# A change to a kernel

A Trainium2 kernel in raw Bass. Each change is traced through the code before it is run; then its result is given, and at the end why.

## The inputs

From the reference program:

~~~python
D_MODEL = 1024
BATCH = 1
SEQ = 256
DEPTH = 1
DEC_BATCH = 1
DEC_SEQ = 64
PAST_LEN = 512
CHUNK = 64
Q_BLOCK = 128
FOX_HD = 64
FOX_HEADS = (D_MODEL // 2) // FOX_HD
FOX_W = FOX_HEADS * FOX_HD
DIFF_HD = 64
DIFF_HEADS = (D_MODEL // 2) // (2 * DIFF_HD)
DIFF_W = DIFF_HEADS * 2 * DIFF_HD
MIX_WIDTH = FOX_W + DIFF_W
OFF_FQ = 0
OFF_FK = OFF_FQ + FOX_W
OFF_FV = OFF_FK + FOX_W
OFF_FF = OFF_FV + FOX_W
OFF_DQ = OFF_FF + FOX_HEADS
OFF_DK = OFF_DQ + DIFF_W
OFF_DV = OFF_DK + DIFF_W
IN_COLS = OFF_DV + DIFF_W
NUM_BUCKETS = 32
MAX_DISTANCE = 128
N_EXPERTS = 32
TOP_K = 4
D_FF = D_MODEL
SWIGLU_LIMIT = 7.0
SWIGLU_ALPHA = 1.702
PLE_DIM = 256
NORM_EPS = 1e-6
SUBLN_EPS = 1e-5
NEG_INF = -1e30
FORGET_BIAS_INIT = 2.0
kernel_name = "fox_diff_hybrid_moe_stream_step"
_drawn_inputs = setup_inputs
def setup_inputs(seed: int = 0) -> dict:
    key = jax.random.key(seed)
    ks = iter(jax.random.split(key, 40))
    f32 = jnp.float32
    def nrm(shape, scale=1.0):
        return jax.random.normal(next(ks), shape, f32) * scale
    inp = {}
    inp["x_prompt"] = nrm((BATCH, SEQ, D_MODEL))
    inp["x_sample"] = nrm((DEC_BATCH, DEC_SEQ, D_MODEL))
    inp["p_prompt"] = nrm((DEPTH, BATCH, SEQ, PLE_DIM))
    inp["p_sample"] = nrm((DEPTH, DEC_BATCH, DEC_SEQ, PLE_DIM))
    inp["cache_fox_k"] = nrm((DEPTH, DEC_BATCH, PAST_LEN, FOX_HEADS, FOX_HD))
    inp["cache_fox_v"] = nrm((DEPTH, DEC_BATCH, PAST_LEN, FOX_HEADS, FOX_HD))
    inp["cache_fox_logf"] = jax.nn.log_sigmoid(FORGET_BIAS_INIT + nrm((DEPTH, DEC_BATCH, PAST_LEN, FOX_HEADS)))
    inp["cache_diff_k"] = nrm((DEPTH, DEC_BATCH, PAST_LEN, DIFF_HEADS, 2, DIFF_HD))
    inp["cache_diff_v"] = nrm((DEPTH, DEC_BATCH, PAST_LEN, DIFF_HEADS, 2 * DIFF_HD))
    inp["g_mix"] = 1.0 + nrm((DEPTH, D_MODEL), 0.02)
    inp["w_in"] = nrm((DEPTH, D_MODEL, IN_COLS), D_MODEL ** -0.5)
    inp["b_forget"] = FORGET_BIAS_INIT + nrm((DEPTH, FOX_HEADS), 0.1)
    inp["diff_lambda"] = nrm((DEPTH, 4, DIFF_HD), 0.1)
    inp["diff_subln_g"] = 1.0 + nrm((DEPTH, 2 * DIFF_HD), 0.02)
    inp["rel_bias_table"] = nrm((NUM_BUCKETS, DIFF_HEADS), 0.1)
    inp["w_o"] = nrm((DEPTH, MIX_WIDTH, D_MODEL), MIX_WIDTH ** -0.5)
    inp["g_ffn"] = 1.0 + nrm((DEPTH, D_MODEL), 0.02)
    inp["w_router"] = nrm((DEPTH, D_MODEL, N_EXPERTS), D_MODEL ** -0.5)
    inp["b_router"] = nrm((DEPTH, N_EXPERTS), 0.01)
    inp["w_gate"] = nrm((DEPTH, N_EXPERTS, D_MODEL, D_FF), D_MODEL ** -0.5)
    inp["b_gate"] = nrm((DEPTH, N_EXPERTS, D_FF), 0.01)
    inp["w_up"] = nrm((DEPTH, N_EXPERTS, D_MODEL, D_FF), D_MODEL ** -0.5)
    inp["b_up"] = nrm((DEPTH, N_EXPERTS, D_FF), 0.01)
    inp["w_down"] = nrm((DEPTH, N_EXPERTS, D_FF, D_MODEL), D_FF ** -0.5)
    inp["b_down"] = nrm((DEPTH, N_EXPERTS, D_MODEL), 0.01)
    inp["g_ple"] = 1.0 + nrm((DEPTH, D_MODEL), 0.02)
    inp["w_ple_gate"] = nrm((DEPTH, D_MODEL, D_MODEL), D_MODEL ** -0.5)
    inp["w_ple_proj"] = nrm((DEPTH, PLE_DIM, D_MODEL), PLE_DIM ** -0.5)
    inp["g_final"] = 1.0 + nrm((D_MODEL,), 0.02)
    return inp
def setup_inputs(seed=0):
    import zlib
    import numpy as np
    out = dict(_drawn_inputs(seed))
    spreads = {}
    factors = {'b_gate': 8.0, 'b_up': 8.0, 'b_down': 8.0, 'g_ple': 44.966, 'g_final': 7.454}
    for name, (base, spread) in spreads.items():
        noise = np.random.default_rng([zlib.crc32(name.encode()), seed]).standard_normal(out[name].shape)
        drawn = base * np.exp(spread * noise) if base else spread * noise
        out[name] = jnp.asarray(drawn.astype(out[name].dtype))
    for name, factor in factors.items():
        out[name] = (out[name] * factor).astype(out[name].dtype)
    return out
~~~

## The kernel

This version passes the check below. Parts that the changes do not touch are left out, as marked.

~~~python
from contextlib import ExitStack
import itertools
import math
import numpy as np
import concourse.bass as bass
from concourse import mybir
F32 = mybir.dt.float32
BF16 = mybir.dt.bfloat16
I32 = mybir.dt.int32
U32 = mybir.dt.uint32
ALU = mybir.AluOpType
ACT = mybir.ActivationFunctionType
AXX = mybir.AxisListType.X
P = 128
D = 1024
DC = D // P
SEQ, DEC, PAST = 256, 64, 512
NTOK = SEQ + DEC
ROWS = [128, 128, 64]
COL = [64, 192, 0]
NT = 3
FH, HD = 8, 64
DH = 4
GW = 512
# ... lines 25 to 30 left out
NE, TOPK = 32, 4
LIMIT, ALPHA = 7.0, 1.702
NB, MAXD = 32, 128
KEYS = PAST + NTOK
SLOTS = 64
RUNS = NTOK // SLOTS
# ... lines 37 to 43 stand in the diff
CHUNK_SLOTS = 8
SC = [(0, 128), (128, 384), (384, 960)]
SW = 960
BC = [(512, 640), (384, 640), (0, 576)]
BW = 640
def t5_ranges():
    nb, me = NB // 2, NB // 4
    rels = list(range(-(PAST + P - 1), P))
    out = []
    for rel in rels:
        n = abs(rel)
        nf = np.float32(max(n, me))
        large = me + int(np.float32(np.log(nf / np.float32(me)) / np.float32(math.log(MAXD / me))) * np.float32(nb - me))
        b = (nb if rel > 0 else 0) + (n if n < me else min(large, nb - 1))
        if out and out[-1][0] == b:
            out[-1][2] = rel
        else:
            out.append([b, rel, rel])
    return out, rels[0]
def build(nc, A, O):
    ctx = ExitStack()
    with ctx:
        def sb(name, shape, dt=F32):
            return ctx.enter_context(nc.sbuf_tensor(name, shape, dt))
        def sem(name):
            return ctx.enter_context(nc.semaphore(name))
        ps = ctx.enter_context(nc.psum_tensor("ps", [P, 8, 512], F32))
        psf = ps[:, :, :].rearrange("p b n -> p (b n)")
        ring = sb("ring", [P, RING, DC * 512])
        early = sb("early", [P, 2, DC * 512])
        X = sb("X", [P, NT, D])
        H = sb("H", [P, NT, D])
        hT = sb("hT", [P, DC, NTOK])
        area = sb("area", [P, 9216])
# ... lines 78 to 97 left out
        def cut(n):
            nonlocal a
            a += n
            return area[:, a - n:a]
        tokT = cut(GW).rearrange("p (c n s) -> p c n s", c=QC, n=2)
        actT = cut(GW).rearrange("p (c n s) -> p c n s", c=QC, n=2)
        tok_rows, gate, sig, up, act, yrow = [cut(GW) for _ in range(6)]
        past_rows = a
        bias32 = area[0:3 * NE, 0:3 * D]
        bparts = cut(3 * D // 2)[0:3 * NE, :].bitcast(BF16).rearrange("p (r n) -> p r n", r=3)
        sel = cut(SLOTS // 2)[0:3 * NE, :].bitcast(BF16)
        ident_e = cut(NE)[0:3 * NE, :]
# ... lines 110 to 118 stand in the diff
        mask = masks[:, TOPK - 1]
        first = cut(COLS)
        mask4 = cut(NT * P).rearrange("p (t n) -> p t n", t=NT)
        pair_of = cut(P)
        thr = cut(1)
        eid = cut(1)
        need = cut(1)
# ... lines 126 to 130 left out
        ident = sb("ident", [P, P])
# ... lines 132 to 148 left out
        mx = sb("mx", [P, 16, NT])
        rs = sb("rs", [P, 16, NT])
        ri = sb("ri", [P, 16, NT])
        cc = sb("cc", [P, DH, NT])
        lam = sb("lam", [P, 4])
# ... lines 154 to 165 stand in the diff
        bvec = ring[0:DH, 2, 3072:3840]
        zvec = ring[0:DH, 1, 0:768]
        squares_of = ring[:, 2, 3072:4096].rearrange("p (t n) -> p t n", t=2)
        chunks = ring[:, 3:5, :].rearrange("p b n -> p (b n)")
        wv = piece(0)
        wout = [piece(3), piece(4)]
        wple = early[:, :, :].rearrange("p b n -> p (b n)").rearrange("p (c n) -> p c n", c=DC)
        ple = ring[:, 0, 0:NT * D].rearrange("p (t n) -> p t n", t=NT)
        wproj = ring[:, 2, 0:2048].rearrange("p (c n) -> p c n", c=2)
        pT = ring[:, 2, 2048:2688].rearrange("p (c n) -> p c n", c=2)
# ... lines 176 to 183 stand in the diff
        x_in, g_in, small_in, kc_in, vc_in, ff_in, tab_in = [sem(n) for n in ("x_in", "g_in", "small_in", "kc_in", "vc_in", "ff_in", "tab_in")]
        bias_in, bias_part, bias_rest, rel_out, rel_rows, rel_in, out_dma = [sem(n) for n in ("bias_in", "bias_part", "bias_rest", "rel_out", "rel_rows", "rel_in", "out_dma")]
        wqk = [sem(f"wqk{i}") for i in range(CHUNK_SLOTS)]
        wv_in, wout_in = sem("wv_in"), sem("wout_in")
        consts = sem("consts")
        logs_out, logs_in = sem("logs_out"), [sem("logs_in0"), sem("logs_in1")]
        dve_seq, act_seq, pool_seq = sem("dve_seq"), sem("act_seq"), sem("pool_seq")
        sumsq, rstd_ok, rows_ok = sem("sumsq"), sem("rstd_ok"), sem("rows_ok")
        gT_ps, gT_sb = sem("gT_ps"), sem("gT_sb")
        hT_ps, hT_sb = sem("hT_ps"), sem("hT_sb")
        kc_ps, kc_sb = sem("kc_ps"), sem("kc_sb")
        ff_ps, zabs, lse, lf_ok = sem("ff_ps"), sem("zabs"), sem("lse"), sem("lf_ok")
        ct_ps, ct_sb = sem("ct_ps"), sem("ct_sb")
        u_ps, u_sb = sem("u_ps"), sem("u_sb")
        kr_ps, kr_sb = sem("kr_ps"), sem("kr_sb")
        s_ps, s_sb, exp_ok, prob_ok = sem("s_ps"), sem("s_sb"), sem("exp_ok"), sem("prob_ok")
        pt_ps, pt_sb, o_ps, o_sb = sem("pt_ps"), sem("pt_sb"), sem("o_ps"), sem("o_sb")
        sub_ss, sub_rstd, mixed_ok = sem("sub_ss"), sem("sub_rstd"), sem("mixed_ok")
        wo_ps, x1_ok = sem("wo_ps"), sem("x1_ok")
# ... lines 203 to 218 stand in the diff
        OFF = {(1, "q"): OFF_D, (1, "k"): OFF_D + GW, (1, "v"): OFF_D + 2 * GW, (0, "q"): 0, (0, "k"): GW, (0, "v"): 2 * GW}
        PRODUCTS = [(1, "q", 0), (1, "k", 0),
                    (1, "q", 1), (1, "k", 1), (1, "v", 0), (1, "v", 1), (1, "v", 2),
                    (1, "q", 2), (1, "k", 2),
# ... lines 223 to 231 left out
        CHUNKS = [i for i, (x, kind, m) in enumerate(PRODUCTS) if kind != "v"]
# ... lines 233 to 254 left out
        def lin(i, m, a=0):
            reg, c = i
            return c * m + a if reg is None else reg * m + (c * m + a)
        def item(i, d=0):
            return (i[0], i[1] + d)
        def gate_bank(t):
# ... lines 261 to 268 stand in the diff
        def _(sp):
            sp.dma_start(X[:, 0:2, :], A["x_prompt"][0].rearrange("(t p) n -> p t n", p=P)).then_inc(x_in, 16)
            sp.dma_start(X[0:DEC, 2, :], A["x_sample"][0]).then_inc(x_in, 16)
            for x, n in enumerate(("cache_fox_k", "cache_diff_k")):
# ... lines 273 to 275 left out
            def load_chunk(k):
                x, kind, m = PRODUCTS[CHUNKS[k]]
                o = OFF[x, kind] + m * P
                sp.dma_start(chunk(k), w_in[:, :, o:o + P]).then_inc(wqk[k % CHUNK_SLOTS], 16)
            def load_values(x):
                sp.dma_start(wv, w_in[:, :, OFF[x, "v"]:OFF[x, "v"] + GW]).then_inc(wv_in, 16)
# ... lines 282 to 288 left out
            def load(e, s):
                src = wexp[s // 2][bass.ds(e, 1), s % 2].rearrange("a p c n -> (a p) c n") if not isinstance(e, int) else wexp[s // 2][e, s % 2]
                sp.dma_start(ring[:, s, :].rearrange("p (c n) -> p c n", c=QC), src).then_inc(wst[s], 16)
            def wait_used(i, s):
                sp.wait_ge(piece_used, lin(i, PPI, s + 1))
            def load_logs(h):
                if h >= 2:
                    sp.wait_ge(s_sb, 2 * DH + h - 1)
                sp.dma_start(logs[:, h % 2, :], cscr[h:h + 1, :].to_broadcast([P, KEYS])).then_inc(logs_in[h % 2], 16)
# ... lines 298 to 310 left out
            for h in range(2):
                sp.dma_start(wout[h], w_o[:, :, h * GW:(h + 1) * GW]).then_inc(wout_in, 16)
# ... lines 313 to 318 left out
            for r, nm in enumerate(("b_gate", "b_up", "b_down")):
                for k in range(3):
                    sp.dma_start(bias32[k * NE:(k + 1) * NE, r * D:(r + 1) * D], A[nm][0]).then_inc(bias_in, 16)
# ... lines 322 to 329 left out
            sp.wait_ge(items_ok, 1)
            n1 = sp.value_load(cnti[0:1, 0:1], min_val=NE - 1, max_val=ITEMS - 1)
# ... lines 332 to 336 left out
            wait_used((n1, 0), 2)
            sp.dma_start(wproj, A["w_ple_proj"][0].rearrange("(c p) n -> p c n", p=P)).then_inc(tail_in[1], 16)
            wait_used((n1, 0), 3)
            sp.dma_start(prow[:, 0:2, :], A["p_prompt"][0, 0].rearrange("(t p) n -> p t n", p=P)).then_inc(tail_in[2], 16)
            sp.dma_start(prow[0:DEC, 2, :], A["p_sample"][0, 0]).then_inc(tail_in[2], 16)
            sp.dma_start(gfin, A["g_final"].rearrange("(a n) -> a n", a=1).to_broadcast([P, D])).then_inc(tail_in[2], 16)
            sp.wait_ge(rows_ok, 3 * NT + 2)
            sp.dma_start(O["y_prompt"][0].rearrange("(t p) n -> p t n", p=P), H[:, 0:2, :]).then_inc(y_out, 16)
            sp.wait_ge(rows_ok, 4 * NT)
            sp.dma_start(O["y_sample"][0], H[0:DEC, 2, :]).then_inc(y_out, 16)
            sp.wait_ge(y_out, 32)
        @block.gpsimd
        def _(pool):
            g = nc.gpsimd
            n = 0
            def link(ins):
                nonlocal n
                n += 1
                ins.then_inc(pool_seq, 1)
                pool.wait_ge(pool_seq, n)
# ... lines 357 to 360 left out
            tri(ident[:, :], 0, P, ALU.is_equal, 0.0).then_inc(consts, 1)
# ... lines 362 to 369 left out
            g.memset(ones[:, :], 1.0).then_inc(consts, 1)
            def power(tile, width, scale, eps, src_sem, src_n, dst_sem):
                pool.wait_ge(src_sem, src_n)
                link(g.tensor_scalar(tile, tile, scale, eps, ALU.mult, ALU.add))
                g.tensor_tensor(tile, tile, half[0:tile.shape[0], 0:width], ALU.pow).then_inc(dst_sem, 1)
            def norm_power(k, t):
                power(ss[0:ROWS[t], k, t:t + 1], 1, 1.0 / D, EPS, sumsq, NT * k + t + 1, rstd_ok)
            pool.wait_ge(consts, 2)
            for t in range(NT):
                norm_power(0, t)
# ... lines 380 to 388 stand in the diff
            pool.wait_ge(rel_out, 16)
            g.dma_start(rscr.rearrange("h p n -> p h n")[:, :, 0:768], rvec.unsqueeze(0).to_broadcast([P, DH, 768])).then_inc(rel_rows, 16)
            pool.wait_ge(rel_rows, 16)
            skew = bass.AP(rscr.tensor, P - 1, [[768, P], [769 * P, DH], [1, BW]])
# ... lines 393 to 407 left out
            for k in (2, 1):
                pool.wait_ge(bias_part, 3 - k)
                v = bias32[0:k * NE, :]
                g.tensor_tensor(v, v, bparts[0:k * NE, :, :].rearrange("p r n -> p (r n)"), ALU.subtract).then_inc(bias_rest, 1)
# ... lines 412 to 418 stand in the diff
                rr = slice(NE * j, NE * (j + 1))
# ... lines 420 to 447 stand in the diff
        @block.scalar
        def _(act_e):
            s = nc.scalar
            n = 0
            def link(ins):
                nonlocal n
                n += 1
                ins.then_inc(act_seq, 1)
                act_e.wait_ge(act_seq, n)
# ... lines 457 to 460 left out
            def squares(k, t):
                r = ROWS[t]
                s.activation(H[0:r, t, :], X[0:r, t, :], ACT.Square, accum_out=ss[0:r, k, t:t + 1]).then_inc(sumsq, 1)
            def evac_T(k, gi):
                for c in range(DC):
                    act_e.wait_ge(hT_ps, DC * k + c + 1)
                    s.activation(hT[:, c, :], ps[:, c, 0:NTOK], ACT.Copy, scale=gT[:, 8 * gi + c:8 * gi + c + 1]).then_inc(hT_sb, 1)
            act_e.wait_ge(x_in, 32)
            for t in range(NT):
                squares(0, t)
            s.dma_start(bf[:, :], A["b_forget"].to_broadcast([P, FH])).then_inc(small_in, 16)
            s.dma_start(dlam, A["diff_lambda"].rearrange("a b c -> a (b c)").to_broadcast([P, 4 * HD])).then_inc(small_in, 16)
            s.dma_start(subg[:, :], A["diff_subln_g"].to_broadcast([P, P])).then_inc(small_in, 16)
            s.dma_start(br[:, :], A["b_router"].to_broadcast([P, NE])).then_inc(small_in, 16)
            s.dma_start(gE[:, :, :], A["g_ffn"][0].rearrange("(h p c) -> p h c", h=2, c=QC)).then_inc(small_in, 16)
            s.dma_start(wr[:, :, :], A["w_router"][0].rearrange("(c p) n -> p c n", p=P)).then_inc(small_in, 16)
            act_e.wait_ge(gT_sb, 1)
            evac_T(0, 0)
            act_e.wait_ge(zabs, 1)
            act_e.wait_ge(consts, 2)
            link(s.activation(z[:, 2, :], z[:, 1, :], ACT.Exp, scale=-1.0))
            s.activation(z[:, 3, :], z[:, 2, :], ACT.Ln, bias=ones[:, 0:1]).then_inc(lse, 1)
            def evac_product(i):
                x, kind, m = PRODUCTS[i]
                act_e.wait_ge(u_ps, i + 1)
# ... lines 486 to 498 left out
            act_e.wait_ge(zabs, 2)
            s.activation(lam[:, 2:4], lam[:, 0:2], ACT.Exp).then_inc(lse, 1)
            def evac_PT(i):
                act_e.wait_ge(pt_ps, i + 1)
                if i >= 2:
                    act_e.wait_ge(o_ps, i - 1)
                s.activation(PTs[:, i % 2, 0:384], ps[:, 4, 0:384], ACT.Copy)
                s.activation(PTs[:, i % 2, 384:640], ps[:, 5, 0:256], ACT.Copy)
                s.activation(PTs[0:64, i % 2, 640:704], ps[0:64, 5, 256:320], ACT.Copy).then_inc(pt_sb, 1)
            def evac_O(i):
                act_e.wait_ge(o_ps, i + 1)
# ... lines 510 to 516 left out
            def exponents(u):
                act_e.wait_ge(s_sb, u + 1)
# ... lines 519 to 541 left out
            for j, c in enumerate((4, 5, 6, 7, 0, 1, 2, 3)):
                act_e.wait_ge(hT_ps, DC + j + 1)
                s.activation(hT[:, c, :], ps[:, c, 0:NTOK], ACT.Copy).then_inc(hT_sb, 1)
            parts = bparts.rearrange("p r n -> p (r n)")
            act_e.wait_ge(bias_in, 16 * 9)
            s.activation(parts, bias32, ACT.Copy).then_inc(bias_part, 1)
            for k in (2, 1):
                act_e.wait_ge(bias_rest, 3 - k)
                s.activation(parts[0:k * NE, :], bias32[0:k * NE, :], ACT.Copy).then_inc(bias_part, 1)
            for t in range(NT):
                act_e.wait_ge(x1_ok, 2 * (t + 1))
                squares(1, t)
# ... lines 554 to 571 stand in the diff
            trip(FIRST)
            act_e.wait_ge(items_ok, 1)
            n1 = act_e.value_load(cnti[0:1, 0:1], min_val=NE - 1, max_val=ITEMS - 1)
            with act_e.Fori(0, n1) as j:
                trip((j, 1))
            act_e.wait_ge(pT_ps, 1)
            s.activation(pT, psf[:, 0:1024].rearrange("p (c n) -> p c n", c=2)[:, :, 0:NTOK], ACT.Copy).then_inc(pT_sb, 1)
            for t in range(NT):
                r = ROWS[t]
                act_e.wait_ge(pj_ps, t + 1)
                s.activation(ple[0:r, t, :], psf[0:r, ple_bank(t) * 512:(ple_bank(t) + 2) * 512], ACT.Copy).then_inc(pj_sb, 1)
            act_e.wait_ge(x2_ok, 1)
            squares(2, 0)
            def evac_tile(t):
                r = ROWS[t]
                act_e.wait_ge(hT_ps, 2 * DC + t + 1)
                for c in range(DC):
                    ins = s.activation(hT[:, c, COL[t]:COL[t] + r], ps[:, 4 + c // 4, (c % 4) * P:(c % 4) * P + r],
                                       ACT.Copy, scale=gT[:, 16 + c:17 + c])
                ins.then_inc(hT_sb, 1)
            evac_tile(0)
            for t in range(1, NT):
                act_e.wait_ge(x2_ok, t + 1)
                squares(2, t)
            for t in range(NT):
                r = ROWS[t]
                for h in range(2):
                    act_e.wait_ge(gt_ps, 2 * t + h + 1)
                    src = ps[0:r, gate_bank(t) + h, :] if t < 2 else down(ps[:, gate_bank(t), :], h)
                    s.activation(tsig[0:r, h * GW:(h + 1) * GW], src, ACT.Sigmoid).then_inc(tg_ok, 1)
                    if h == 0 and t + 1 < NT:
                        evac_tile(t + 1)
                act_e.wait_ge(x3_ok, t + 1)
                squares(3, t)
        @block.tensor
        def _(pe):
            T = nc.tensor
            def mm(out, lhsT, rhs, first, last):
                return T.matmul(out, lhsT, rhs, start=first, stop=last)
            pe.wait_ge(consts, 1)
            pe.wait_ge(g_in, 16 * 3)
            T.transpose(ps[:, 7, 0:24], grow[:, :], ident[0:24, 0:24]).then_inc(gT_ps, 1)
# ... lines 614 to 636 left out
            def cumsums():
                pe.wait_ge(lf_ok, 1)
                pe.wait_ge(consts, 2)
# ... lines 640 to 653 left out
                mm(ps[0:DEC, 6, q + 2 * FH:q + 3 * FH], upto[0:DEC, 0:DEC], LF[0:DEC, 2, :], False, True).then_inc(ct_ps, 1)
            def project(i):
                x, kind, m = PRODUCTS[i]
# ... lines 657 to 679 left out
            def scores(p):
# ... lines 681 to 685 left out
                for t in range(NT):
                    lo, hi = SC[t]
# ... lines 688 to 708 left out
            def values(i):
# ... lines 710 to 722 left out
                mm(ps[0:DEC, b, 2 * P:2 * P + w], PT[0:DEC, 640:704], vnew[x][0:DEC, 2, c0:c0 + w], False, True).then_inc(o_ps, 1)
# ... lines 724 to 803 left out
            for t in range(NT):
                r = ROWS[t]
                last = mm(ps[:, 7, NT * NE:NT * NE + 1], mask4[0:r, t, :], ones[0:r, 0:1], t == 0, t == NT - 1)
            last.then_inc(pos_ps, 1)
            def gather(i):
                pe.wait_ge(pick_ok, lin(i, 1, 1))
# ... lines 810 to 821 stand in the diff
                return last
            def tokens(i):
                pe.wait_ge(rows_sb, lin(i, 1, 1))
                columns_of(tok_rows, TOK_BANK).then_inc(tokT_ps, 1)
            def bias(r, b):
                for n in range(2):
                    mm(down(ps[:, b, :], n), sel, bparts[:, r, n * GW:(n + 1) * GW], True, False)
            def product(i, s, stat, b):
                pe.wait_ge(wst[s], lin(i, 16, 16))
                w = ring[:, s, :].rearrange("p (c n) -> p c n", c=QC)
                for c in range(QC):
                    for n in range(2):
                        last = mm(down(ps[:, b, :], n), stat[:, c, s % 2, :], w[:, c, n * GW:(n + 1) * GW], False, s % 2 == 1 and c == QC - 1)
                last.then_inc(piece_used, 1)
            def trip(i):
                pe.wait_ge(tok_ok, lin(i, 1, 1))
                pe.wait_ge(sel_ok, lin(i, 1, 1))
                bias(0, G_BANK)
# ... lines 840 to 855 stand in the diff
                product(i, 5, actT, Y_BANK)
            def tables():
                pe.wait_ge(pair_ok, 1)
                mm(ps[0:1, TAB_BANK, 128:128 + EXTRA], eid, pairs, True, True)
                mm(ps[:, TAB_BANK, 160:160 + EXTRA], pair_of, pairs, True, True).then_inc(table_ps, 1)
            gather(FIRST)
            pe.wait_ge(need_ok, 1)
            mm(ps[:, TAB_BANK, 100:101], below[:, :], need, True, True)
            mm(ps[0:1, TAB_BANK, 101:102], need, ones[:, 0:1], True, True).then_inc(rank_ps, 1)
# ... lines 865 to 867 left out
            pe.wait_ge(items_ok, 1)
            n1 = pe.value_load(cnti[0:1, 0:1], min_val=NE - 1, max_val=ITEMS - 1)
# ... lines 870 to 880 left out
            def tile_to_T(t):
                r = ROWS[t]
                pe.wait_ge(rows_ok, 2 * NT + t + 1)
                for c in range(DC):
                    last = T.transpose(ps[:, 4 + c // 4, (c % 4) * P:(c % 4) * P + r], H[0:r, t, c * P:(c + 1) * P], ident[0:r, 0:r])
                last.then_inc(hT_ps, 1)
            def project_ple(t):
                r = ROWS[t]
                if t == 2:
                    pe.wait_ge(pj_sb, 1)
                for h in range(2):
# ... lines 892 to 902 stand in the diff
                pe.wait_ge(hT_sb, 2 * DC + t + 1)
                if t == 2:
                    for c in range(DC):
                        for h in range(2):
                            last = mm(down(ps[:, gate_bank(t), :], h), hT[:, c, 0:DEC], wple[:, c, h * GW:(h + 1) * GW], c == 0, c == DC - 1)
                            if c == DC - 1:
                                last.then_inc(gt_ps, 1)
                    continue
                for h in range(2):
                    for c in range(DC):
                        last = mm(ps[0:r, gate_bank(t) + h, :], hT[:, c, COL[t]:COL[t] + r], wple[:, c, h * GW:(h + 1) * GW], c == 0, c == DC - 1)
                    last.then_inc(gt_ps, 1)
                    if h == 0 and t + 1 < NT:
                        tile_to_T(t + 1)
        @block.vector
        def _(dve):
            V = nc.vector
            n = 0
            def link(ins):
                nonlocal n
                n += 1
                ins.then_inc(dve_seq, 1)
                dve.wait_ge(dve_seq, n)
# ... lines 926 to 945 left out
            V.scalar_tensor_tensor(z[:, 1, :], z[:, 0, :], -1.0, z[:, 0, :], ALU.mult, ALU.max).then_inc(zabs, 1)
            dve.wait_ge(lse, 1)
            V.scalar_tensor_tensor(LF[:, :, :].rearrange("p t h -> p (t h)"), z[:, 0, :], 0.0, z[:, 3, :], ALU.min, ALU.subtract).then_inc(lf_ok, 1)
# ... lines 949 to 951 left out
            V.tensor_reduce(lam[:, 0:2], dlam.rearrange("p (a n) -> p a n", a=2)[:, :, 0:64], AXX, ALU.add).then_inc(zabs, 1)
# ... lines 953 to 956 left out
            V.tensor_copy(cq[0:DEC, 2, :], ps[0:DEC, 6, NTOK + 2 * FH:NTOK + 3 * FH]).then_inc(ct_sb, 1)
# ... lines 958 to 1023 left out
            for p in range(PAIRS):
# ... lines 1025 to 1028 left out
                if p == 5:
                    dve.wait_ge(o_sb, DH)
                    for t in range(NT):
# ... lines 1032 to 1034 left out
                        for hh in range(DH):
                            v = H[0:r, t, GW + hh * P:GW + (hh + 1) * P]
                            ins = V.scalar_tensor_tensor(squares_of[0:r, t % 2, hh * P:(hh + 1) * P], v, 1.0, v, ALU.mult, ALU.mult,
                                                         accum_out=ssd[0:r, t, hh:hh + 1])
# ... lines 1039 to 1048 left out
            def add_out(t, h):
# ... lines 1050 to 1052 left out
                V.tensor_tensor(X[0:r, t, h * GW:(h + 1) * GW], src, X[0:r, t, h * GW:(h + 1) * GW], ALU.add).then_inc(x1_ok, 1)
            def normed_T(t):
                r = ROWS[t]
                dve.wait_ge(hn_ps, t + 1)
                V.tensor_tensor(hT[:, :, COL[t]:COL[t] + r], psf[:, 6 * 512:8 * 512].rearrange("p (c n) -> p c n", n=P)[:, :, 0:r],
                                gT[:, 8:16].unsqueeze(2).to_broadcast([P, DC, r]), ALU.mult).then_inc(hn_sb, 1)
            def route(t):
# ... lines 1060 to 1065 left out
                V.tensor_scalar(wsum[0:r, 0, t:t + 1], top[0:r, t, 0:1], -1.0, None, ALU.mult).then_inc(top_ok, 1)
                link(V.tensor_scalar(masks[0:r, 0, t, :], iota_e[0:r, :], topf[0:r, t, 0:1], None, ALU.is_equal))
                for k in range(1, TOPK):
                    ins = V.scalar_tensor_tensor(masks[0:r, k, t, :], iota_e[0:r, :], topf[0:r, t, k:k + 1], masks[0:r, k - 1, t, :], ALU.is_equal, ALU.add)
                    link(ins)
                V.tensor_copy(mask4[0:r, t, :].rearrange("p (j n) -> p j n", n=NE),
                              mask[0:r, t, :].unsqueeze(1).to_broadcast([r, RUNS - 1, NE])).then_inc(mask_ok, 1)
            dve.wait_ge(consts, 3)
            for k in range(3):
# ... lines 1075 to 1081 stand in the diff
            add_out(1, 0)
            normed_T(0)
            add_out(1, 1)
            scaled_rows(1, 1).then_inc(rows_ok, 1)
            route(0)
# ... lines 1087 to 1095 left out
            for t in range(NT):
                r = ROWS[t]
                ins = V.scalar_tensor_tensor(posm[0:r, t, 0:NE], ps[0:r, 7, t * NE:(t + 1) * NE], 1.0, mask[0:r, t, :], ALU.add, ALU.mult)
            link(ins)
            for t in range(NT):
# ... lines 1101 to 1125 stand in the diff
                V.tensor_tensor(tokT, ps[:, TOK_BANK, :].rearrange("p (c n s) -> p c n s", c=QC, n=2), g, ALU.mult).then_inc(tok_ok, 1)
# ... lines 1127 to 1166 stand in the diff
            n0 = n
            with dve.Fori(0, n1) as j:
                trip((j, 1))
            cnt_tail = 0
            def tlink(ins):
                nonlocal cnt_tail
# ... lines 1173 to 1192 stand in the diff
                r = ROWS[t]
                dve.wait_ge(pj_sb, t + 1)
                for h in range(2):
                    dve.wait_ge(tg_ok, 2 * t + h + 1)
                    c = slice(h * GW, (h + 1) * GW)
                    tlink(V.tensor_tensor(tsig[0:r, c], ple[0:r, t, c], tsig[0:r, c], ALU.mult))
# ... lines 1199 to 1221 left out
    arrays, ins, outs = {}, {}, {}
# ... lines 1223 to 1225 left out
        ins[name] = nc.dram_tensor("in_" + name, arr.shape, F32, kind="ExternalInput").ap()
# ... lines 1227 to 1237 left out
~~~

## The check

Each version is built for the chip and then run in the instruction-level simulator with its race detector on. The run must end, and the outputs must be finite and agree with the reference within bounds. A version can fail by a data race, a semaphore race, a deadlock, NaN or inf, wrong values, a read of memory that it has not written, or a refusal by the build. The simulator fills memory that was never written with NaN and refuses most reads of bytes that still belong to an earlier tile.

## Change 1, to the kernel above

~~~diff
--- before.py
+++ after.py
@@ -37,7 +37,6 @@
 EXTRA = NTOK * TOPK // (SLOTS + 1) + 1
 ITEMS = NE + EXTRA
 COLS = ITEMS + 2
-FAR = 4096
 RING = 6
 PPI = 6
 QC = 4
@@ -110,9 +109,9 @@
         pick = cut(NT * SLOTS).rearrange("p (t n) -> p t n", t=NT)
         iota_s = cut(SLOTS)
         posm = cut(NT * NE).rearrange("p (t n) -> p t n", t=NT)
-        slotv = cut(NT * NE).rearrange("p (t n) -> p t n", t=NT)
-        place = cut(NT * NE).rearrange("p (t n) -> p t n", t=NT)
-        slotc = cut(NT)
+        comb = cut(NT * NE).rearrange("p (t n) -> p t n", t=NT)
+        pickw = cut(NT * P).rearrange("p (t n s) -> p t n s", t=NT, n=2)
+        wT = cut(NTOK)
         iota_e = cut(NE)
         L = cut(NT * NE).rearrange("p (t n) -> p t n", t=NT)
         masks = cut(TOPK * NT * NE).rearrange("p (k t n) -> p k t n", k=TOPK, t=NT)
@@ -154,12 +153,7 @@
         top = sb("top", [P, NT, 8])
         topi = sb("topi", [P, NT, 8], U32)
         topf = sb("topf", [P, NT, 8])
-        w4 = sb("w4", [P, NT, TOPK])
         wsum = sb("wsum", [P, 4, NT])
-        tok4 = sb("tok4", [P, NT])
-        rowtab = sb("rowtab", [P, COLS], U32)
-        rowi = sb("rowi", [P, 1], U32)
-        far = sb("far", [P, 1])
         gE = sb("gE", [P, 2, QC])
         itemtab = sb("itemtab", [1, COLS], I32)
         cnti = sb("cnti", [1, 1], I32)
@@ -176,8 +170,6 @@
         prow = ring[:, 3, 0:768].rearrange("p (t n) -> p t n", t=NT)
         gfin = ring[:, 3, 768:1792]
         tsig = ring[:, 3, 1792:2816]
-        Yg = [v.rearrange("p (k n) -> p k n", n=D) for v in (ring[:, 4, :], ring[:, 5, :], area[:, 0:TOPK * D])]
-        yscr = nc.dram_tensor("expert_rows", [NTOK * TOPK * 2, GW], F32, kind="Internal").ap()
         cscr = nc.dram_tensor("running_logs", [FH, KEYS], F32, kind="Internal").ap()
         rvec = nc.dram_tensor("rel_vector", [DH, 768], F32, kind="Internal").ap()
         rscr = nc.dram_tensor("rel_by_distance", [DH, P, 769], F32, kind="Internal").ap()
@@ -203,16 +195,16 @@
         hn_ps, hn_sb = sem("hn_ps"), sem("hn_sb")
         lg_ps, mask_ok, pos_ps, top_ok, w_exp = sem("lg_ps"), sem("mask_ok"), sem("pos_ps"), sem("top_ok"), sem("w_exp")
         y_out = sem("y_out")
-        items_ok, scatter_turn = sem("items_ok"), sem("scatter_turn")
+        items_ok = sem("items_ok")
         wst = [sem(f"wst{i}") for i in range(RING)]
         piece_used = sem("piece_used")
-        pick_ok, sel_ok, rows_ps, rows_sb, rownum_ok = [sem(n) for n in ("pick_ok", "sel_ok", "rows_ps", "rows_sb", "rownum_ok")]
+        pick_ok, sel_ok, rows_ps, rows_sb = [sem(n) for n in ("pick_ok", "sel_ok", "rows_ps", "rows_sb")]
+        pickw_ok, wT_ps, wT_sb, x_ps, x_add = [sem(n) for n in ("pickw_ok", "wT_ps", "wT_sb", "x_ps", "x_add")]
         tokT_ps, tok_ok, actT_ps, actT_ok = [sem(n) for n in ("tokT_ps", "tok_ok", "actT_ps", "actT_ok")]
         g_sb, sig_ok, up_sb, act_ok = sem("g_sb"), sem("sig_ok"), sem("up_sb"), sem("act_ok")
-        y_sb, rowi_ok, y_dma, yrow_free = sem("y_sb"), sem("rowi_ok"), sem("y_dma"), sem("yrow_free")
+        y_sb = sem("y_sb")
         pair_ok, need_ok, rank_ps, table_ps = sem("pair_ok"), sem("need_ok"), sem("rank_ps"), sem("table_ps")
         tail_in = [sem(f"tail_in{i}") for i in range(3)]
-        yg = [sem(f"yg{i}") for i in range(NT)]
         x2_ok, pT_ps, pT_sb, pj_ps, pj_sb, gt_ps, tg_ok, x3_ok = [sem(n) for n in ("x2_ok", "pT_ps", "pT_sb", "pj_ps", "pj_sb", "gt_ps", "tg_ok", "x3_ok")]
         block = ctx.enter_context(nc.Block())
         OFF_D = OFF_FF + FH
@@ -261,8 +253,10 @@
             return (2, 6, 2)[t]
         def ple_bank(t):
             return (0, 6, 0)[t]
+        def last_bank(t):
+            return (6, 4, 2)[t]
         FIRST = (None, 0)
-        G_BANK, U_BANK, Y_BANK, ROWS_BANK, TOK_BANK, ACT_BANK, TAB_BANK, NUM_BANK = range(8)
+        G_BANK, U_BANK, Y_BANK, ROWS_BANK, TOK_BANK, ACT_BANK, X_BANK, TAB_BANK = range(8)
         def down(tile, n):
             return tile[n * SLOTS:(n + 1) * SLOTS, :]
         @block.sync
@@ -380,9 +374,9 @@
             link(g.memset(zvec, 0.0))
             link(g.memset(bvec, 0.0))
             pool.wait_ge(tab_in, 16)
-            ranges, first = t5_ranges()
+            ranges, lowest = t5_ranges()
             for b, lo, hi in ranges:
-                lo, hi = lo - first, hi - first + 1
+                lo, hi = lo - lowest, hi - lowest + 1
                 last = g.tensor_scalar(bvec[:, lo:hi], zvec[:, lo:hi], tabT[:, b:b + 1], None, ALU.add)
             link(last)
             g.dma_start(rvec[:, :], bvec).then_inc(rel_out, 16)
@@ -412,7 +406,8 @@
             pool.wait_ge(o_sb, NO)
             g.iota(iota_s, [[1, SLOTS]], base=0, channel_multiplier=0, allow_small_or_imprecise_dtypes=True)
             g.iota(iota_e, [[1, NE]], base=0, channel_multiplier=0, allow_small_or_imprecise_dtypes=True)
-            g.iota(tok4[:, :], [[TOPK * P, NT]], base=TOPK - FAR, channel_multiplier=TOPK, allow_small_or_imprecise_dtypes=True)
+            g.memset(pick[:, 2, :], 0.0)
+            g.memset(comb[:, 2, :], 0.0)
             link(g.iota(iota_x, [[1, EXTRA]], base=0, channel_multiplier=0, allow_small_or_imprecise_dtypes=True))
             link(g.iota(tabf[0:1, :], [[1, COLS]], base=0, channel_multiplier=0, allow_small_or_imprecise_dtypes=True))
             for j in range(RUNS - 1):
@@ -420,28 +415,10 @@
                 link(g.memset(thr[rr, :], float(SLOTS * (j + 1))))
                 link(g.memset(pair_of[rr, :], -float(SLOTS * (j + 1))))
                 link(g.iota(eid[rr, :], [[0, 1]], base=0, channel_multiplier=1, allow_small_or_imprecise_dtypes=True))
-            for h in range(2):
-                ins = g.memset(down(far[:, :], h), float(2 * FAR + h))
-            ins.then_inc(consts, 1)
+            g.memset(first, 0.0).then_inc(consts, 1)
             pool.wait_ge(consts, 3)
             for t in range(NT):
                 norm_power(1, t)
-            pool.wait_ge(items_ok, 1)
-            n1 = pool.value_load(cnti[0:1, 0:1], min_val=NE - 1, max_val=ITEMS - 1)
-            pool.sem_inc(yrow_free, 1)
-            with pool.Fori(0, n1 + 1) as i:
-                pool.wait_ge(rowi_ok, i + 1)
-                pool.wait_ge(y_sb, i + 1)
-                pool.sem_inc(scatter_turn, 1)
-                g.indirect_dma_start(out=yscr[:, :], out_offset=bass.IndirectOffsetOnAxis(ap=rowi[:, 0:1], axis=0),
-                                     in_=yrow, in_offset=None, bounds_check=2 * NTOK * TOPK - 1,
-                                     oob_is_err=False).then_inc(y_dma, 16)
-                pool.wait_ge(y_dma, i * 16 + 16)
-                pool.sem_inc(yrow_free, 1)
-            for t in range(NT):
-                r = ROWS[t]
-                g.dma_start(Yg[t][0:r, :, :],
-                            yscr[2 * t * P * TOPK:2 * (t * P + r) * TOPK, :].rearrange("(p k h) n -> p k (h n)", k=TOPK, h=2)).then_inc(yg[t], 16)
             for k in (2, 3):
                 for t in range(NT):
                     norm_power(k, t)
@@ -554,18 +531,18 @@
             for t in range(NT):
                 r = ROWS[t]
                 act_e.wait_ge(top_ok, t + 1)
-                s.activation(w4[0:r, t, :], top[0:r, t, 0:TOPK], ACT.Exp, bias=wsum[0:r, 0, t:t + 1],
-                             accum_out=wsum[0:r, 1, t:t + 1]).then_inc(w_exp, 1)
+                s.activation(comb[0:r, t, :], L[0:r, t, :], ACT.Exp, bias=wsum[0:r, 0, t:t + 1]).then_inc(w_exp, 1)
             def token_rows(i):
                 act_e.wait_ge(rows_ps, lin(i, 1, 1))
                 s.activation(tok_rows, ps[:, ROWS_BANK, :], ACT.Copy).then_inc(rows_sb, 1)
             def trip(i):
                 act_e.wait_ge(g_sb, lin(i, 1, 1))
                 s.activation(sig, gate, ACT.Sigmoid, scale=ALPHA).then_inc(sig_ok, 1)
+                act_e.wait_ge(wT_ps, lin(i, 1, 1))
+                s.activation(wT, ps[:, TOK_BANK, 0:NTOK], ACT.Copy).then_inc(wT_sb, 1)
                 token_rows(item(i, 1))
                 act_e.wait_ge(actT_ps, lin(i, 1, 1))
                 s.activation(actT.rearrange("p c n s -> p (c n s)"), ps[:, ACT_BANK, :], ACT.Copy).then_inc(actT_ok, 1)
-                act_e.wait_ge(yrow_free, lin(i, 1, 1))
                 act_e.wait_ge(piece_used, lin(i, PPI, 6))
                 s.activation(yrow, ps[:, Y_BANK, :], ACT.Copy).then_inc(y_sb, 1)
             token_rows(FIRST)
@@ -810,12 +787,23 @@
                 for t in range(NT):
                     r = ROWS[t]
                     for n in range(2):
-                        mm(down(ps[:, ROWS_BANK, :], n), pick[0:r, t, :], H[0:r, t, n * GW:(n + 1) * GW], t == 0, t == NT - 1)
+                        last = mm(down(ps[:, ROWS_BANK, :], n), pick[0:r, t, :], H[0:r, t, n * GW:(n + 1) * GW], t == 0, t == NT - 1)
+                last.then_inc(rows_ps, 1)
+            def slot_weights(i):
+                pe.wait_ge(pickw_ok, lin(i, 1, 1))
                 for t in range(NT):
                     r = ROWS[t]
-                    for n in range(2):
-                        last = mm(down(ps[:, NUM_BANK, 0:1], n), pick[0:r, t, :], slotc[0:r, t:t + 1], t == 0, t == NT - 1)
-                last.then_inc(rows_ps, 1)
+                    last = T.transpose(ps[:, TOK_BANK, COL[t]:COL[t] + r], pickw[0:r, t, :, :].rearrange("p n s -> p (n s)"), ident[0:r, 0:r])
+                last.then_inc(wT_ps, 1)
+            def give_back(t, b):
+                for n in range(2):
+                    last = mm(ps[:, b + n, :], down(wT, n)[:, COL[t]:COL[t] + P], down(yrow, n), True, True)
+                last.then_inc(x_ps, 1)
+            def give_back_before(i, t):
+                if i is not FIRST:
+                    pe.wait_ge(y_sb, lin(i, 1))
+                    pe.wait_ge(x_add, lin(item(i, -1), NT, t + 1))
+                    give_back(t, X_BANK)
             def columns_of(rows, b):
                 for c in range(QC):
                     last = T.transpose(ps[:, b, c * P:(c + 1) * P], rows[:, c::QC], ident[:, :])
@@ -840,16 +828,19 @@
                 product(i, 0, tokT, G_BANK)
                 if i is FIRST:
                     tables()
+                give_back_before(i, 0)
                 product(i, 1, tokT, G_BANK)
+                give_back_before(i, 1)
                 bias(1, U_BANK)
                 product(i, 2, tokT, U_BANK)
+                give_back_before(i, 2)
                 product(i, 3, tokT, U_BANK)
-                if i is not FIRST:
-                    pe.wait_ge(y_sb, lin(i, 1))
                 bias(2, Y_BANK)
+                slot_weights(i)
                 gather(item(i, 1))
                 pe.wait_ge(act_ok, lin(i, 1, 1))
                 columns_of(act, ACT_BANK).then_inc(actT_ps, 1)
+                pe.wait_ge(wT_sb, lin(i, 1, 1))
                 tokens(item(i, 1))
                 pe.wait_ge(actT_ok, lin(i, 1, 1))
                 product(i, 4, actT, Y_BANK)
@@ -892,11 +883,20 @@
                     for c in range(2):
                         last = mm(ps[0:r, ple_bank(t) + h, :], pT[:, c, COL[t]:COL[t] + r], wproj[:, c, h * GW:(h + 1) * GW], c == 0, c == 1)
                 last.then_inc(pj_ps, 1)
-            pe.wait_ge(y_sb, n1 + 1)
-            pe.wait_ge(rownum_ok, n1 + 2)
-            for t in range(NT):
-                project_ple(t)
+            for t in range(NT):
+                if t == 0:
+                    pe.wait_ge(y_sb, n1 + 1)
+                    pe.wait_ge(x_add, n1 * NT + 1)
+                if t == 1:
+                    pe.wait_ge(tok_ok, n1 + 2)
+                give_back(t, last_bank(t))
+            project_ple(0)
+            pe.wait_ge(x2_ok, 1)
+            project_ple(1)
+            pe.wait_ge(x2_ok, 2)
             tile_to_T(0)
+            project_ple(2)
+            pe.wait_ge(x2_ok, 3)
             pe.wait_ge(pj_sb, NT)
             for t in range(NT):
                 r = ROWS[t]
@@ -1075,7 +1075,7 @@
                 rr = slice(k * NE, (k + 1) * NE)
                 ins = V.tensor_copy(ident_e[rr, :], ident[rr, rr])
             link(ins)
-            V.memset(first, 0.0)
+            dve.sem_inc(x_add, 1)
             add_out(0, 0)
             add_out(0, 1)
             scaled_rows(1, 0).then_inc(rows_ok, 1)
@@ -1101,25 +1101,25 @@
                 r = ROWS[t]
                 ins = V.tensor_scalar(posm[0:r, t, 0:NE], posm[0:r, t, 0:NE], -1.0, None, ALU.add)
             link(ins)
-            for t in range(NT):
-                r = ROWS[t]
-                ins = V.tensor_reduce(place[0:r, t, :], masks[0:r, :, t, :].rearrange("p k e -> p e k"), AXX, ALU.add)
-            link(ins)
-            for t in range(NT):
-                r = ROWS[t]
-                ins = V.tensor_scalar(slotv[0:r, t, 0:NE], place[0:r, t, :], -1.0, tok4[0:r, t:t + 1], ALU.mult, ALU.add)
-            link(ins)
             def picks(i, e):
                 for t in range(NT):
                     r = ROWS[t]
-                    V.tensor_scalar(pick[0:r, t, :], iota_s[0:r, :], posm[0:r, t, bass.ds(e, 1)], first[0:r, bass.ds(lin(i, 1), 1)],
-                                    ALU.subtract, ALU.is_equal)
-                V.tensor_copy(slotc, slotv[:, :, bass.ds(e, 1)].rearrange("p t a -> p (t a)")).then_inc(pick_ok, 1)
+                    ins = V.tensor_scalar(pick[0:r, t, :], iota_s[0:r, :], posm[0:r, t, bass.ds(e, 1)], first[0:r, bass.ds(lin(i, 1), 1)],
+                                          ALU.subtract, ALU.is_equal)
+                ins.then_inc(pick_ok, 1)
+            def weighted_picks(i, e):
+                dve.wait_ge(pick_ok, lin(i, 1, 1))
+                V.tensor_tensor(pickw, pick.unsqueeze(2).to_broadcast([P, NT, 2, SLOTS]),
+                                comb[:, :, bass.ds(e, 1)].unsqueeze(3).to_broadcast([P, NT, 2, SLOTS]), ALU.mult).then_inc(pickw_ok, 1)
+            def add_before(i, t):
+                if i is not FIRST:
+                    dve.wait_ge(x_ps, lin(item(i, -1), NT, t + 1))
+                    add_rows(t, X_BANK).then_inc(x_add, 1)
+            def add_rows(t, b):
+                r = ROWS[t]
+                return V.tensor_tensor(X[0:r, t, :], psf[0:r, b * 512:(b + 2) * 512], X[0:r, t, :], ALU.add)
             def selected(e):
                 V.tensor_copy(sel, ident_e[:, bass.ds(e, 1)].to_broadcast([3 * NE, SLOTS])).then_inc(sel_ok, 1)
-            def row_table(i):
-                dve.wait_ge(rows_ps, lin(i, 1, 1))
-                V.tensor_scalar(rowtab[:, bass.ds(lin(i, 1), 1)], ps[:, NUM_BANK, 0:1], 2.0, far[:, 0:1], ALU.mult, ALU.add).then_inc(rownum_ok, 1)
             def token_columns(i):
                 dve.wait_ge(tokT_ps, lin(i, 1, 1))
                 g = gE[:, :, :].rearrange("p h c -> p c h").unsqueeze(3).to_broadcast([P, QC, 2, SLOTS])
@@ -1127,40 +1127,48 @@
             def expert_of(i):
                 return i[1] if i[0] is None else dve.value_load(itemtab[0:1, bass.ds(lin(i, 1), 1)], min_val=0, max_val=NE - 1)
             def trip(i):
+                add_before(i, 0)
                 dve.wait_ge(piece_used, lin(i, PPI, 2))
                 V.tensor_scalar(gate, ps[:, G_BANK, :], LIMIT, None, ALU.min).then_inc(g_sb, 1)
+                add_before(i, 1)
                 dve.wait_ge(sig_ok, lin(i, 1, 1))
                 V.tensor_tensor(gate, gate, sig, ALU.mult)
+                add_before(i, 2)
                 dve.wait_ge(piece_used, lin(i, PPI, 4))
                 V.tensor_scalar(up, ps[:, U_BANK, :], LIMIT, -LIMIT, ALU.min, ALU.max).then_inc(up_sb, 1)
                 dve.wait_ge(up_sb, lin(i, 1, 1))
                 V.scalar_tensor_tensor(act, up, 1.0, gate, ALU.add, ALU.mult).then_inc(act_ok, 1)
-                row_table(item(i, 1))
+                dve.wait_ge(wT_ps, lin(i, 1, 1))
+                weighted_picks(item(i, 1), expert_of(item(i, 1)))
+                dve.wait_ge(pickw_ok, lin(i, 1, 2))
+                dve.wait_ge(rows_ps, lin(i, 1, 2))
                 picks(item(i, 2), expert_of(item(i, 2)))
                 selected(expert_of(item(i, 1)))
                 token_columns(item(i, 1))
-                dve.wait_ge(yrow_free, lin(i, 1, 1))
-                V.tensor_copy(rowi[:, 0:1], rowtab[:, bass.ds(lin(i, 1), 1)]).then_inc(rowi_ok, 1)
             selected(0)
             picks(FIRST, 0)
-            row_table(FIRST)
-            picks(item(FIRST, 1), 1)
             dve.wait_ge(rank_ps, 1)
             link(V.tensor_copy(rank, ps[:, TAB_BANK, 100:101]))
             link(V.tensor_scalar(cnti[0:1, 0:1], ps[0:1, TAB_BANK, 101:102], float(NE - 1), None, ALU.add))
             V.tensor_scalar(pairs, iota_x, rank, need, ALU.is_equal, ALU.mult).then_inc(pair_ok, 1)
             token_columns(FIRST)
+            for t in range(NT):
+                r = ROWS[t]
+                dve.wait_ge(w_exp, t + 1)
+                link(V.scalar_tensor_tensor(comb[0:r, t, :], comb[0:r, t, :], 1.0, mask[0:r, t, :], ALU.mult, ALU.mult,
+                                            accum_out=wsum[0:r, 1, t:t + 1]))
+                link(V.reciprocal(wsum[0:r, 2, t:t + 1], wsum[0:r, 1, t:t + 1]))
+                ins = V.tensor_scalar(comb[0:r, t, :], comb[0:r, t, :], wsum[0:r, 2, t:t + 1], None, ALU.mult)
+            link(ins)
+            weighted_picks(FIRST, 0)
+            dve.wait_ge(pickw_ok, 1)
+            dve.wait_ge(rows_ps, 1)
+            picks(item(FIRST, 1), 1)
             dve.wait_ge(table_ps, 1)
             link(V.tensor_copy(tabf[0:1, NE:NE + EXTRA], ps[0:1, TAB_BANK, 128:128 + EXTRA]))
             link(V.memset(tabf[0:1, NE + EXTRA:COLS], 0.0))
             V.tensor_copy(first[:, NE:NE + EXTRA], ps[:, TAB_BANK, 160:160 + EXTRA])
             V.tensor_copy(itemtab[0:1, :], tabf[0:1, :]).then_inc(items_ok, 1)
-            for t in range(NT):
-                r = ROWS[t]
-                dve.wait_ge(w_exp, t + 1)
-                link(V.reciprocal(wsum[0:r, 2, t:t + 1], wsum[0:r, 1, t:t + 1]))
-                ins = V.tensor_scalar(w4[0:r, t, :], w4[0:r, t, :], wsum[0:r, 2, t:t + 1], None, ALU.mult)
-            link(ins)
             trip(FIRST)
             dve.wait_ge(items_ok, 1)
             n1 = dve.value_load(cnti[0:1, 0:1], min_val=NE - 1, max_val=ITEMS - 1)
@@ -1173,20 +1181,14 @@
                 cnt_tail += 1
                 ins.then_inc(dve_seq, 1)
                 dve.wait_ge(dve_seq, n0 + cnt_tail)
-            def combine(t):
-                r = ROWS[t]
-                dve.wait_ge(yg[t], 16)
-                for k in range(TOPK):
-                    ins = V.scalar_tensor_tensor(X[0:r, t, :], Yg[t][0:r, k, :], w4[0:r, t, k:k + 1], X[0:r, t, :], ALU.mult, ALU.add)
-                    if k < TOPK - 1:
-                        tlink(ins)
-                ins.then_inc(x2_ok, 1)
             def close(t):
                 r = ROWS[t]
                 dve.wait_ge(rstd_ok, 3 * NT + t + 1)
                 V.scalar_tensor_tensor(H[0:r, t, :], X[0:r, t, :], ss[0:r, 3, t:t + 1], gfin[0:r, :], ALU.mult, ALU.mult).then_inc(rows_ok, 1)
             for t in range(NT):
-                combine(t)
+                dve.wait_ge(x_ps, n1 * NT + t + 1)
+                add_rows(t, last_bank(t)).then_inc(x2_ok, 1)
+            for t in range(NT):
                 scaled_rows(2, t).then_inc(rows_ok, 1)
             dve.wait_ge(tail_in[2], 48)
             for t in range(NT):
~~~

### Trace

1. Hunks in order:
   - FAR goes. `slotv`, `place` and `slotc` go; `comb`, `pickw` and `wT` are cut from `area`.
   - `w4`, `tok4`, `rowtab`, `rowi` and `far` go, as do `Yg` and `yscr`.
   - Semaphores for scatter and row numbers go; `pickw_ok`, `wT_ps`, `wT_sb`, `x_ps` and `x_add` come.
   - `last_bank` is (6, 4, 2); X_BANK is 6, TAB_BANK is 7, NUM_BANK is gone.
   - Pool: `first` becomes `lowest`; memsets of `pick[:, 2]`, `comb[:, 2]` and `first`; the scatter loop goes.
   - ACT: exponentials of `L` into `comb`; a `wT` copy in the trip; the `yrow_free` wait goes.
   - PE: `slot_weights`, `give_back`, a reordered trip, a reordered tail.
   - DVE: initial `x_add`, `weighted_picks`, `add_before`, normalised `comb`, new tail adds into X.

2. Space and shapes. EXTRA = 20 and COLS = 54. Removed words are 96+96+3 = 195; added words are 96+384+320 = 800. Growth is 605 words. The cuts reach 7929 of 9216 words at `need`; the cuts after it are left out, but the names seen there (`iota_x`, `pairs`, `tabf`) are tens of words each. Is `weighted_picks` legal? It has three free dims per operand, [NT, 2, SLOTS], and `pickw` is contiguous. The printed `token_columns` uses the same form, three free dims [QC, 2, SLOTS] on a `tensor_tensor`.

3. Are the 64 idle partitions of tile 2 defined? `g.memset(pick[:, 2, :], 0.0)` and the same for `comb` precede `g.memset(first, 0.0).then_inc(consts, 1)`, with linked Pool instructions between them. DVE waits `consts` 3 before routing, and ACT writes `comb` only after DVE's `top_ok`. The zeros are in place before both writers.

4. Weights. ACT writes exp(L − max), with the bias −top[0]. DVE multiplies by the 0/1 `mask`, accumulates into `wsum[.,1]`, takes the reciprocal and scales, with links between dependent steps. That is the softmax over the chosen four, and the exponent is at most 0. `weighted_picks` pairs each slot with its token's weight and duplicates it for n = 0, 1, so `wT` rows 64n+s match `yrow` rows 64n+s.

5. Picks by hand. `picks(FIRST)` gives pick_ok 1, `picks(1)` gives 2, and trip i gives i+3. `weighted_picks(i+1)` waits pick_ok i+2. It also follows wT_ps i+1, so the transposes have finished with the old `pickw`. Then DVE waits pickw_ok i+2 and rows_ps i+2 before overwriting `pick`. In trip 0 these are 2 and 2; in trip 10 they are 12 and 12. The overwrite of `pick` is ordered.

6. Bank 4 carries two products. `slot_weights(i)` follows tok_ok i+1, so the earlier token columns have been read. `tokens(i+1)` follows `pe.wait_ge(wT_sb, lin(i, 1, 1))`, so the weights have been copied out. ACT copies `wT` after the sigmoid and then serves `token_rows(i+1)`; PE sends `wT_ps` before `gather(i+1)`. The two queues advance in that order.

7. X_BANK covers banks 6 and 7, and bank 7 holds the tables. Can item 1's give-back overwrite a table before it is read? It waits `y_sb` 1, which follows product 5 of trip 0, which needs `act_ok` 1. DVE issues that after both table copies. The two give-back matmuls use row tiles at 0 and 64 and go to different banks, as the Trainium skill's PSUM page requires of different row tiles at the same time.

8. Counts of `x_add`: one initial increment, then three per item from 1 on. Item 1: give_back t=0 needs 1, t=1 needs 2, t=2 needs 3; DVE supplies 2, 3 and 4 after the respective adds. Item 20: t=0 needs 58, and 1+57 = 58 is available. At the end `x_add` = 1+3·n1, and the tail asks n1·3+1. Each X row's next add is ordered by this chain as well. `yrow` and `wT` are rewritten only after the PE instructions that follow the earlier give-backs.

9. Tail banks. give_back(0) uses 6/7 after `x_add`. give_back(1) uses 4/5 after tok_ok n1+2, and bank 5 was released by `actT_ok`. give_back(2) uses 2/3 after `y_sb` n1+1 and the `rows_sb` wait inside `tokens`. `project_ple(1)` returns to 6/7 after x2_ok 1, which follows DVE's read of them. No collision appears.

10. Tail order on PE: `project_ple(0)`, wait x2_ok 1, `project_ple(1)`, wait x2_ok 2, `tile_to_T(0)`, then `project_ple(2)`. Previously all three projections preceded `tile_to_T(0)`. Can `tile_to_T(0)` start before `project_ple(2)`? It begins with `pe.wait_ge(rows_ok, 2 * NT + t + 1)`, i.e. 7. `rows_ok` counts three from `scaled_rows(0, .)`, three from `scaled_rows(1, .)`, three from `scaled_rows(2, .)` and three from `close`, agreeing with the SP wait for 12. The seventh is `scaled_rows(2, 0)`.

11. What releases the seventh? The body of `scaled_rows` is left out, but it normalises X by `ss[., 2, 0]`, and its sibling `close` waits on `rstd_ok`. That statistic comes from Pool's `norm_power(2, 0)`, which waits sumsq 2·3+0+1 = 7. The seventh `sumsq` is ACT's `squares(2, 0)`.

12. ACT's printed tail is unchanged. It runs `for t in range(NT)` with `act_e.wait_ge(pj_ps, t + 1)` and a copy, and only afterwards `act_e.wait_ge(x2_ok, 1)` and `squares(2, 0)`. So `squares(2, 0)` needs pj_ps 3. `project_ple(0)` and `project_ple(1)` give 1 and 2; the third comes from `project_ple(2)`, behind `tile_to_T(0)` on PE's queue. The cycle is: PE waits rows_ok 7, DVE waits for the rstd, Pool waits sumsq 7, ACT waits pj_ps 3, which PE has yet to issue. Could another increment reach `pj_ps`? The printed code has just the one in `project_ple`. Nothing breaks the cycle.

13. Weighing. The new loop accesses close by their counts. The tail cycle holds on every schedule because it follows from queue order alone. The only unseen link is the rstd wait inside `scaled_rows`, and without it the normalised rows would have no ordering after their statistic. The forecast is a hang after the last item, with PE at `tile_to_T(0)` and ACT at the third `pj_ps` wait.

Verdict before the run: it deadlocks (chance of passing: 3 in 100).

### Result

The version deadlocked.

~~~text
DeadlockException: Deadlock detected!
simulate(): machine quiescent with 64 timeline(s) still parked — deadlock:
  core 0 I-1948: parked on SemWait { wait: SyncWait { sync_type: semaphore, id: 133, ant_name: Some("rows_ok"), wait_mode: sem_ge_imm, wait_value: Some(7), wait_reg: None }, receive_overhead_ns: 29 }
  core 0 I-249: parked on SemWait { wait: SyncWait { sync_type: semaphore, id: 133, ant_name: Some("rows_ok"), wait_mode: sem_ge_imm, wait_value: Some(11), wait_reg: None }, receive_overhead_ns: 0 }
  core 0 I-2782: parked on SemWait { wait: SyncWait { sync_type: semaphore, id: 132, ant_name: Some("rstd_ok"), wait_mode: sem_ge_imm, wait_value: Some(7), wait_reg: None }, receive_overhead_ns: 7 }
~~~

## Trying a fix

Steps 10 to 12 found this: PE I-1948 is parked on `rows_ok` 7 and DVE I-2782 on `rstd_ok` 7; SP's `rows_ok` 11 only follows. A repair must issue `project_ple(2)`, ACT's third `pj_ps`, ahead of `tile_to_T(0)`.

~~~diff
--- before.py
+++ after.py
@@ -894,7 +894,7 @@
             pe.wait_ge(x2_ok, 1)
             project_ple(1)
+            project_ple(2)
             pe.wait_ge(x2_ok, 2)
             tile_to_T(0)
-            project_ple(2)
             pe.wait_ge(x2_ok, 3)
             pe.wait_ge(pj_sb, NT)
~~~

`project_ple(2)` needs only `pj_sb` 1, which ACT supplies after `pj_ps` 1, and it reuses banks 0 and 1, which that copy has released. ACT then reaches `squares(2, 0)`, so `rstd_ok` 7 and `rows_ok` 7 follow. Banks 4 and 5 stay guarded by `x2_ok` 2 and banks 2 and 3 by `x2_ok` 3. No count changes. The remaining risk is a race or wrong values in the new accumulation that the hang hid. Chance of passing: 87 in 100.

The patched version passed the check.

The pass confirms that the reordered tail ends and that the outputs, new accumulation included, agree with the reference without a reported race; the patched version was not run on a chip. The patch cures the fault and gives up the place of `project_ple(2)` behind `tile_to_T(0)`. "needs only `pj_sb` 1" is too narrow: it is also queued behind `pe.wait_ge(x2_ok, 1)`. "A repair must issue `project_ple(2)`" ahead of `tile_to_T(0)` is too strict: moving ACT's third `ple` copy behind `squares(2, 0)` would also open the cycle in the printed code (not run).

## Why change 1 failed

The rule is in the code: each queue passes its waits in program order, so a wait cannot be met by an increment behind it on the queue that waits, nor by one on another queue that depends on such an increment. Before the change, the third `pj_ps` increment stood ahead of `tile_to_T(0)`, in the order in which ACT consumes. The skill page on hangs names an unsatisfiable set of semaphore waits as a cause, so a chip would hang too (not run).

The trace in hindsight. Steps 10 to 12 decided it. Step 11 leaned on the left-out body of `scaled_rows`; the failing run supports it, since a wait on `rstd_ok` 7 was parked beside `rows_ok` 7. The printed message does not show the waits of Pool on `sumsq` 7 and of ACT on `pj_ps` 3; those come from the printed code, and the patch that passed moves exactly the increment that they lack. The failing run stopped in the tail and left the weights of step 4 unproven. The patched version leaves the lines of steps 3 to 8 alone, keeps the `x2_ok` waits that step 9 relied on, and passed with values in bounds, which bears those steps out.

To carry over. When a change reorders the instructions of one engine, follow each wait back through every engine's queue to its increment, and check that the unchanged engines still consume in an order the new sequence can supply.
